# Move the MLP pre-norm's per-token scale from the rows before the up-projection to the outputs of the down-projection, with a new schedule for the post-norm, transposes and first up units

A Trainium2 kernel in raw Bass, reviewed for correctness before it was run.

## The reference

~~~python
import jax, jax.numpy as jnp
from jax import lax
import numpy as np
import math
D_MODEL = 2048
BATCH = 1
SEQ = 256
DEPTH = 1
CHUNK = 64
D_MIX = D_MODEL
D_A = D_MIX // 2
D_B = D_MIX - D_A
GROUP_DIM = 64
N_GROUPS_A = D_A // GROUP_DIM
N_GROUPS_B = D_B // GROUP_DIM
CONV_A_WIDTH = 3
CONV_B_WIDTH = 31
D_IN = 3 * D_A + 2 * D_B
D_FF = 4 * D_MODEL
EPS = 1e-6
def rms_norm(x, gain):
    xf = x.astype(jnp.float32)
    y = xf * lax.rsqrt(jnp.mean(xf * xf, axis=-1, keepdims=True) + EPS)
    return (y * gain.astype(jnp.float32)).astype(x.dtype)
def layer_norm(x, gain, bias):
    xf = x.astype(jnp.float32)
    mu = jnp.mean(xf, axis=-1, keepdims=True)
    var = jnp.mean(jnp.square(xf - mu), axis=-1, keepdims=True)
    y = (xf - mu) * lax.rsqrt(var + EPS)
    return (y * gain.astype(jnp.float32) + bias.astype(jnp.float32)).astype(x.dtype)
def causal_dwconv(u, w):
    k, c = w.shape
    return lax.conv_general_dilated(
        u, w[:, None, :].astype(u.dtype),
        window_strides=(1,),
        padding=[(k - 1, 0)],
        dimension_numbers=("NWC", "WIO", "NWC"),
        feature_group_count=c,
    )
def first_inputs(seed: int = 0) -> dict:
    key = jax.random.key(seed)
    ks = jax.random.split(key, 16)
    f32 = jnp.float32
    def normal(k, shape, scale):
        return jax.random.normal(k, shape, f32) * scale
    def gain(k, n):
        return jnp.ones((DEPTH, n), f32) + normal(k, (DEPTH, n), 0.02)
    return {
        "x": normal(ks[0], (BATCH, SEQ, D_MODEL), 1.0),
        "mix_pre_gain": gain(ks[1], D_MODEL),
        "w_in": normal(ks[2], (DEPTH, D_MODEL, D_IN), D_MODEL ** -0.5),
        "conv_a_w": normal(ks[3], (DEPTH, CONV_A_WIDTH, D_A), CONV_A_WIDTH ** -0.5),
        "conv_b_w": normal(ks[4], (DEPTH, CONV_B_WIDTH, D_B), CONV_B_WIDTH ** -0.5),
        "conv_b_bias": normal(ks[5], (DEPTH, D_B), 0.02),
        "ln_b_gain": gain(ks[6], D_B),
        "ln_b_bias": normal(ks[7], (DEPTH, D_B), 0.02),
        "w_out": normal(ks[8], (DEPTH, D_MIX, D_MODEL), D_MIX ** -0.5),
        "mix_post_gain": gain(ks[9], D_MODEL),
        "mlp_pre_gain": gain(ks[10], D_MODEL),
        "w_up": normal(ks[11], (DEPTH, D_MODEL, D_FF), D_MODEL ** -0.5),
        "w_down": normal(ks[12], (DEPTH, D_FF, D_MODEL), D_FF ** -0.5),
        "mlp_post_gain": gain(ks[13], D_MODEL),
    }
def first_block(x, mix_pre_gain, w_in, conv_a_w, conv_b_w, conv_b_bias, ln_b_gain,
              ln_b_bias, w_out, mix_post_gain, mlp_pre_gain, w_up, w_down,
              mlp_post_gain):
    h = x
    for l in range(DEPTH):
        u = rms_norm(h, mix_pre_gain[l])
        p = jnp.einsum("bsd,de->bse", u, w_in[l])
        b_gate, c_gate, v_a, val_b, gate_b = jnp.split(
            p, [D_A, 2 * D_A, 3 * D_A, 3 * D_A + D_B], axis=-1)
        y_a = b_gate * causal_dwconv(c_gate * v_a, conv_a_w[l])
        g = val_b * jax.nn.sigmoid(gate_b)
        g = causal_dwconv(g, conv_b_w[l]) + conv_b_bias[l].astype(g.dtype)
        y_b = jax.nn.silu(layer_norm(g, ln_b_gain[l], ln_b_bias[l]))
        mixed = jnp.concatenate([y_a, y_b], axis=-1)
        o = jnp.einsum("bse,ed->bsd", mixed, w_out[l])
        h = h + rms_norm(o, mix_post_gain[l])
        m = rms_norm(h, mlp_pre_gain[l])
        z = jnp.square(jax.nn.relu(jnp.einsum("bsd,df->bsf", m, w_up[l])))
        z = jnp.einsum("bsf,fd->bsd", z, w_down[l])
        h = h + rms_norm(z, mlp_post_gain[l])
    return h
DEPTH_2 = 2
N_A_LAYERS = DEPTH_2 // 2
N_B_LAYERS = DEPTH_2 - N_A_LAYERS
RMS_EPS = 1e-6
E_A = D_MODEL
POOL_WINDOWS = (2, 4, 8, 16)
N_POOL_GROUPS = len(POOL_WINDOWS)
POOL_GROUP_DIM = E_A // N_POOL_GROUPS
HEAD_DIM = 128
HEADS_PER_GROUP = D_MODEL // HEAD_DIM
DILATED_PAIRS = ((128, 1), (512, 4), (2048, 16))
N_DIL_GROUPS = len(DILATED_PAIRS)
E_B = HEADS_PER_GROUP * HEAD_DIM
ROPE_THETA = 10000.0
NEG_INF = -1e30
def rmsnorm(x, g):
    xf = x.astype(jnp.float32)
    inv = lax.rsqrt(jnp.mean(xf * xf, axis=-1, keepdims=True) + RMS_EPS)
    return (xf * inv).astype(x.dtype) * g
def rope_tables(seq):
    inv_freq = 1.0 / (ROPE_THETA ** (jnp.arange(0, HEAD_DIM, 2, dtype=jnp.float32) / HEAD_DIM))
    ang = jnp.arange(seq, dtype=jnp.float32)[:, None] * inv_freq[None, :]
    return jnp.cos(ang), jnp.sin(ang)
def apply_rope(t, cos, sin):
    tf = t.astype(jnp.float32)
    t1, t2 = tf[..., : HEAD_DIM // 2], tf[..., HEAD_DIM // 2:]
    c, s = cos[None, :, None, :], sin[None, :, None, :]
    return jnp.concatenate([t1 * c - t2 * s, t2 * c + t1 * s], axis=-1).astype(t.dtype)
def multiscale_causal_pool(u):
    b, s, _ = u.shape
    u4 = u.reshape(b, s, N_POOL_GROUPS, POOL_GROUP_DIM)
    csum = jnp.cumsum(u4.astype(jnp.float32), axis=1)
    csum = jnp.concatenate([jnp.zeros_like(csum[:, :1]), csum], axis=1)
    win = jnp.asarray(POOL_WINDOWS, dtype=jnp.int32)
    t1 = jnp.arange(1, s + 1, dtype=jnp.int32)[:, None]
    lower = jnp.maximum(t1 - win[None, :], 0)
    c_lo = csum[:, lower, jnp.arange(N_POOL_GROUPS)[None, :], :]
    count = jnp.minimum(t1, win[None, :]).astype(jnp.float32)
    mean = (csum[:, 1:] - c_lo) / count[None, :, :, None]
    return (mean - u4.astype(jnp.float32)).astype(u.dtype)
def dilated_window_attention(q, k, v, window, dilation):
    b, s, h, hd = q.shape
    d = dilation
    nb = window // dilation
    m = s // d
    nblk = -(-m // nb)
    m_pad = nblk * nb
    def residues(t):
        return t.reshape(b, m, d, h, hd).transpose(0, 2, 3, 1, 4)
    qr, kr, vr = residues(q), residues(k), residues(v)
    qb = jnp.pad(qr, ((0, 0), (0, 0), (0, 0), (0, m_pad - m), (0, 0))).reshape(b, d, h, nblk, nb, hd)
    kv_pad = ((0, 0), (0, 0), (0, 0), (nb, m_pad - m), (0, 0))
    kp = jnp.pad(kr, kv_pad).reshape(b, d, h, nblk + 1, nb, hd)
    vp = jnp.pad(vr, kv_pad).reshape(b, d, h, nblk + 1, nb, hd)
    kb = jnp.concatenate([kp[:, :, :, :-1], kp[:, :, :, 1:]], axis=4)
    vb = jnp.concatenate([vp[:, :, :, :-1], vp[:, :, :, 1:]], axis=4)
    scores = jnp.einsum('bdhnqc,bdhnkc->bdhnqk', qb, kb).astype(jnp.float32) * (1.0 / math.sqrt(hd))
    r_idx = jnp.arange(nb)[:, None]
    c_idx = jnp.arange(2 * nb)[None, :]
    band = (c_idx >= r_idx) & (c_idx <= r_idx + nb)
    blk = jnp.arange(nblk)[:, None, None]
    mask = band[None] & (blk * nb + c_idx[None] >= nb)
    scores = jnp.where(mask[None, None, None], scores, NEG_INF)
    lse = jax.nn.logsumexp(scores, axis=-1)
    p = jnp.exp(scores - lse[..., None]).astype(v.dtype)
    out = jnp.einsum('bdhnqk,bdhnkc->bdhnqc', p, vb)
    out = out.reshape(b, d, h, m_pad, hd)[:, :, :, :m]
    lse = lse.reshape(b, d, h, m_pad)[:, :, :, :m]
    out = out.transpose(0, 3, 1, 2, 4).reshape(b, s, h, hd)
    lse = lse.transpose(0, 3, 1, 2).reshape(b, s, h)
    return out, lse
def second_inputs(seed: int = 0) -> dict:
    key = jax.random.key(seed)
    ks = jax.random.split(key, 13)
    f32 = jnp.float32
    x = jax.random.normal(ks[0], (BATCH, SEQ, D_MODEL), f32)
    norm_a = 1.0 + 0.1 * jax.random.normal(ks[1], (N_A_LAYERS, D_MODEL), f32)
    w_in_a = jax.random.normal(ks[2], (N_A_LAYERS, D_MODEL, 2 * E_A), f32) * D_MODEL ** -0.5
    w_grp_a = jax.random.normal(ks[3], (N_A_LAYERS, N_POOL_GROUPS, POOL_GROUP_DIM, POOL_GROUP_DIM), f32) * POOL_GROUP_DIM ** -0.5
    scale_a = 1.0 + 0.1 * jax.random.normal(ks[4], (N_A_LAYERS, E_A), f32)
    w_out_a = jax.random.normal(ks[5], (N_A_LAYERS, E_A, D_MODEL), f32) * E_A ** -0.5
    norm_kv = 1.0 + 0.1 * jax.random.normal(ks[6], (D_MODEL,), f32)
    w_k = jax.random.normal(ks[7], (D_MODEL, E_B), f32) * D_MODEL ** -0.5
    w_v = jax.random.normal(ks[8], (D_MODEL, E_B), f32) * D_MODEL ** -0.5
    norm_b = 1.0 + 0.1 * jax.random.normal(ks[9], (N_B_LAYERS, D_MODEL), f32)
    w_in_b = jax.random.normal(ks[10], (N_B_LAYERS, D_MODEL, N_DIL_GROUPS * E_B + E_B), f32) * D_MODEL ** -0.5
    w_out_b = jax.random.normal(ks[11], (N_B_LAYERS, E_B, D_MODEL), f32) * E_B ** -0.5
    norm_f = 1.0 + 0.1 * jax.random.normal(ks[12], (D_MODEL,), f32)
    return {"x": x, "norm_a": norm_a, "w_in_a": w_in_a, "w_grp_a": w_grp_a, "scale_a": scale_a,
            "w_out_a": w_out_a, "norm_kv": norm_kv, "w_k": w_k, "w_v": w_v, "norm_b": norm_b,
            "w_in_b": w_in_b, "w_out_b": w_out_b, "norm_f": norm_f}
def second_block(x, norm_a, w_in_a, w_grp_a, scale_a, w_out_a, norm_kv, w_k, w_v, norm_b, w_in_b, w_out_b, norm_f):
    b, s, _ = x.shape
    cos, sin = rope_tables(s)
    k_shared = None
    v_shared = None
    for layer in range(DEPTH_2):
        if layer < N_A_LAYERS:
            i = layer
            hdn = rmsnorm(x, norm_a[i])
            proj = hdn @ w_in_a[i]
            u, gate = proj[..., :E_A], proj[..., E_A:]
            pooled = multiscale_causal_pool(u)
            y = jnp.einsum('bsgc,gcd->bsgd', pooled, w_grp_a[i]).reshape(b, s, E_A) * scale_a[i]
            x = x + (y * jax.nn.silu(gate)) @ w_out_a[i]
            if layer == N_A_LAYERS - 1:
                kv_in = rmsnorm(x, norm_kv)
                k_shared = apply_rope((kv_in @ w_k).reshape(b, s, HEADS_PER_GROUP, HEAD_DIM), cos, sin)
                v_shared = (kv_in @ w_v).reshape(b, s, HEADS_PER_GROUP, HEAD_DIM)
        else:
            i = layer - N_A_LAYERS
            hdn = rmsnorm(x, norm_b[i])
            proj = hdn @ w_in_b[i]
            q_all = proj[..., : N_DIL_GROUPS * E_B].reshape(b, s, N_DIL_GROUPS, HEADS_PER_GROUP, HEAD_DIM)
            gate = proj[..., N_DIL_GROUPS * E_B:]
            outs = []
            lses = []
            for g, (window, dilation) in enumerate(DILATED_PAIRS):
                q = apply_rope(q_all[:, :, g], cos, sin)
                o_g, lse_g = dilated_window_attention(q, k_shared, v_shared, window, dilation)
                outs.append(o_g)
                lses.append(lse_g)
            alpha = jax.nn.softmax(jnp.stack(lses, axis=0), axis=0)
            merged = jnp.sum(alpha[..., None].astype(x.dtype) * jnp.stack(outs, axis=0), axis=0)
            merged = merged.reshape(b, s, E_B)
            x = x + (merged * jax.nn.silu(gate)) @ w_out_b[i]
    return rmsnorm(x, norm_f)
def setup_inputs(seed=0):
    out = dict(first_inputs(seed))
    for name, value in second_inputs(seed + 1).items():
        if name != "x":
            out[name + "_2"] = value
    return out
def reference(
    x, mix_pre_gain, w_in, conv_a_w, conv_b_w, conv_b_bias, ln_b_gain, ln_b_bias, w_out,
    mix_post_gain, mlp_pre_gain, w_up, w_down, mlp_post_gain, norm_a_2, w_in_a_2, w_grp_a_2,
    scale_a_2, w_out_a_2, norm_kv_2, w_k_2, w_v_2, norm_b_2, w_in_b_2, w_out_b_2, norm_f_2,
):
    x = first_block(
        x, mix_pre_gain, w_in, conv_a_w, conv_b_w, conv_b_bias, ln_b_gain, ln_b_bias, w_out,
        mix_post_gain, mlp_pre_gain, w_up, w_down, mlp_post_gain,
    )
    return second_block(
        x, norm_a_2, w_in_a_2, w_grp_a_2, scale_a_2, w_out_a_2, norm_kv_2, w_k_2, w_v_2,
        norm_b_2, w_in_b_2, w_out_b_2, norm_f_2,
    )
_drawn_inputs = setup_inputs
def setup_inputs(seed=0):
    import zlib
    import numpy as np
    out = dict(_drawn_inputs(seed))
    spreads = {}
    factors = {'conv_b_bias': 2.733,
     'ln_b_gain': 5.51,
     'ln_b_bias': 6.906,
     'mix_post_gain': 3.548,
     'mlp_pre_gain': 4.074,
     'mlp_post_gain': 4.588,
     'norm_kv_2': 4.753,
     'norm_b_2': 4.571}
    for name, (base, spread) in spreads.items():
        noise = np.random.default_rng([zlib.crc32(name.encode()), seed]).standard_normal(out[name].shape)
        drawn = base * np.exp(spread * noise) if base else spread * noise
        out[name] = __import__('jax').numpy.asarray(drawn.astype(out[name].dtype))
    for name, factor in factors.items():
        out[name] = (out[name] * factor).astype(out[name].dtype)
    return out
~~~

## The kernel before

This version passed the check below.

Parts that the change does not touch are left out, as marked.

~~~python
from contextlib import ExitStack
import numpy as np
import concourse.bass as bass
from concourse import mybir
from concourse.alu_op_type import AluOpType as ALU
F32 = mybir.dt.float32
F32R = mybir.dt.float32r
ACT = mybir.ActivationFunctionType
AX_X = mybir.AxisListType.X
P = 128
TOKENS = 256
HALVES = TOKENS // P
D = 2048
KT = D // P
D_A = D // 2
TILES_A = D_A // P
D_FF = 4 * D
CONV_A = 3
CONV_B = 31
EPS = 1e-6
ROOT = D ** -0.5
HEADS = D // P
GROUPS = 3
DILATIONS = (1, 4, 16)
REACH = 128
SCORE_SCALE = 1.0 / float(P) ** 0.5
POOL_WINDOWS = (2, 4, 8, 16)
N_POOL = len(POOL_WINDOWS)
POOL_PAD = 16
BANK = 512
UNIT = 1024
RAW_SLOTS = 4
SPLIT_SLOTS = 8
NARROW = 256
WIDE = 512
SUPER = 1024
SUPERS = D_FF // SUPER
Z_TILES = SUPER // P
PIECES = [slice(c, c + WIDE) for c in range(0, D, WIDE)]
EARLY = 3
LATE = 1
BEGUN = {"up": ((0, 4, 1, 2, 3), (5,)), "pool": ((0, 4, 1, 2), (3,))}
TURNS_OF_KEYS = ((0, 4), (0, 7), (1, 0), (1, 1))
MASKED = -1e30
TAPS_OUT = 15
CONV_OPS = 3 * TAPS_OUT
CONV_UNITS = 16
TAP_SLOTS = 4
ROW_CONV_B = 0
ROW_CONV_A = ROW_CONV_B + CONV_B
ROW_BIAS_B = ROW_CONV_A + CONV_A
ROW_LN_GAIN = ROW_BIAS_B + 1
ROW_LN_BIAS = ROW_LN_GAIN + 1
ROW_SCALE = ROW_LN_BIAS + 1
ROWS = ROW_SCALE + 2
# ... lines 56 to 73 left out
class Aside:
# ... lines 75 to 78 left out
    def begin(self, steps):
        next(steps)
        self.left.append(steps)
    def step(self):
        while self.left:
            try:
# ... lines 85 to 108 left out
def build(nc, t, out):
    ctx = ExitStack()
    with ctx:
        def sb(name, shape, dt=F32):
            return ctx.enter_context(nc.sbuf_tensor(name, shape, dt))
        signals = []
        def signal(name):
            signals.append(Signal(ctx.enter_context(nc.semaphore(name))))
# ... lines 117 to 126 left out
        feature = early[:, 0:TILES_A * ROWS].rearrange("p (a b) -> p a b", a=TILES_A)
        mean_ones = early[:, TILES_A * ROWS:]
        pt_buf = early[:, 0:3 * P]
        gain_columns = early[:, TILES_A * ROWS:TILES_A * ROWS + 2 * KT]
        rope = sb("rope", [P, 2, TOKENS])
        masks = sb("masks", [P, 2, GROUPS * P], mybir.dt.bfloat16)
        counts = sb("counts", [P, N_POOL, POOL_PAD])
        eps = sb("eps", [P, 1])
        minus_half = sb("minus_half", [P, 1])
        sumsq = sb("sumsq", [P, HALVES, 8])
        rstd = sb("rstd", [P, HALVES])
        soft = sb("soft", [P, HALVES, 4])
        scratch = sb("scratch", [P, 4096 + P])
        partial = sb("partial", [P, 2, BANK])
        value = sb("value", [P, 2, BANK])
        banks = ctx.enter_context(nc.psum_tensor("job_banks", [P, 4, BANK], F32))
        aux = ctx.enter_context(nc.psum_tensor("aux_banks", [P, 4, BANK], F32))
        raw_ready = [signal(f"raw_ready{i}") for i in range(RAW_SLOTS)]
        vectors_ready = signal("vectors_ready")
        const_ready = signal("const_ready")
        gains_ready = signal("gains_ready")
        ident_ready = signal("ident_ready")
        x_ready = [signal(f"x_ready{i}") for i in range(HALVES)]
        row_ready = [signal(f"row_ready{i}") for i in range(2)]
        spilled = [signal(f"residual_spilled{i}") for i in range(HALVES)]
# ... lines 152 to 172 left out
        gate_scaled = signal("gate_scaled")
        centred_squared = signal("centred_squared")
        deviation = signal("deviation")
        exped = signal("exped")
        weighed = signal("weighed")
        pt_copied = signal("pt_copied")
        low_done = signal("low_done")
        x_low = signal("x_low")
        gathered = signal("gathered")
        taken = signal("taken")
        consts_made = signal("consts_made")
        mean_square = signal("mean_square")
        row_scaled = signal("row_scaled")
        features_made = signal("features_made")
        pads_made = signal("pads_made")
        g_made = signal("g_made")
        conv_b_done = signal("conv_b_done")
        conv_a_done = signal("conv_a_done")
        layer_normed = signal("layer_normed")
        product = signal("product")
        residual_added = signal("residual_added")
        pooled = signal("pooled")
        rotated = signal("rotated")
        softened = signal("softened")
        half_made = signal("half_made")
# ... lines 198 to 250 left out
                job.pair = 2
            else:
                job.pair = turns % 2
                turns += 1
            banks_of = [2 * job.pair, 2 * job.pair + 1]
            if job.direct:
                job.bank = banks_of[(group_jobs.index(job) if job in group_jobs else (turns - 1) // 2) % 2]
                banks_of = [job.bank]
            job.before = [in_bank[bank] for bank in banks_of] if job not in ended else [None, None]
            for part, bank in enumerate(banks_of):
                in_bank[bank] = (job, part)
            job.freed = [(taken if job.wide else gathered, (job.id, part)) for part in (0, 1)]
        for job in ended + proj:
            job.freed = [(squared, (job.id, half)) for half in (0, 1)]
        for job in down[0] + vals:
            job.freed = [(kept, (job.id, half)) for half in (0, 1)]
        for i in range(pairs):
            if i > 0:
                mix_b[2 * i].freed = [(squashed, ("gate_b", i))]
                mix_b[2 * i + 1].freed = [(g_made, i)]
            mix_a[3 * i].freed = [(kept, ("c", i))]
            mix_a[3 * i + 1].freed = [(product, ("cv", i))]
            mix_a[3 * i + 2].freed = [(product, ("y_a", i))]
        for i, job in enumerate(group_jobs):
            job.freed = [(product, ("grp", i))]
# ... lines 276 to 315 left out
        def column(row, j):
            return feature[:, j, row:row + 1]
        def bank_at(bank):
            return banks[:, bank, :] if bank < 4 else aux[:, bank - 2, :]
        def pair_of(job):
# ... lines 321 to 325 left out
        def there(e, job):
            e.wait_ge(*(unit_used.at(job.last) if job.direct else gathered.at((job.id, 0))))
        def part_of(job):
            return partial[:, job.pair, :].rearrange("p (f n) -> p f n", f=2)
        def value_of(job):
            return value[:, job.pair, :].rearrange("p (f n) -> p f n", f=2)
        def parts_of_x(buf, kts, halves):
            toks = slice(halves[0] * P, (halves[-1] + 1) * P)
            return bufs[buf][:, kts, 0, toks], bufs[buf][:, kts, 1, toks]
        BOTH = (0, 1)
# ... lines 336 to 350 left out
        def sync(e):
# ... lines 352 to 413 left out
            for half in range(HALVES):
                for c in (2, 0, 3, 1):
                    cols = PIECES[c]
                    e.wait_ge(*(finished if c < 2 else row_scaled).at(("final", half, c)))
                    e.dma_start(out_v[:, half, cols], wide_rows[:, half, cols]).then_inc(*stored.inc("out", by=16))
            e.wait_ge(*stored.at("out"))
        def tensor(e):
# ... lines 421 to 431 left out
            def direct_unit(job, buf, first, u, comes):
# ... lines 433 to 440 left out
                for k in range(job.per_unit):
# ... lines 442 to 445 left out
                    for f in range(2):
# ... lines 447 to 449 left out
                        made = e.matmul(o[:, f, :], wl[:, k, cols], xh, start=False,
                                        stop=kt == job.tiles - 1 and f == 1)
                made.then_inc(*unit_used.inc(n))
            def narrow_unit(job, buf, first, u, halves, low_halves, comes):
                n = job.at + u
                s = n % SPLIT_SLOTS
# ... lines 456 to 480 left out
                if halves[-1] == 1:
                    made.then_inc(*unit_used.inc(n))
            def narrow(job, buf, comes, first=0):
                for u in range(job.count):
# ... lines 485 to 488 left out
                    aside.step()
            def narrow_by_half(two, buf, comes, between, after=None):
                def low_later(job, u):
                    return job is two[1] or u >= job.count - LATE
# ... lines 493 to 497 left out
                for job in two:
# ... lines 499 to 501 left out
                    if after is not None and job is two[0]:
                        after()
            def first_pass(two, buf, comes, order):
                for i in order:
                    job, u = two[i // two[0].count], i % two[0].count
                    narrow_unit(job, buf, 0, u, (0,), (), comes)
                    aside.step()
            def second_pass(two, buf, comes, begun):
                for j, job in enumerate(two):
                    for u in range(job.count):
                        halves = (1,) if j * job.count + u in begun else BOTH
                        narrow_unit(job, buf, 0, u, halves, BOTH, comes)
                        aside.step()
            def narrow_past_norm(two, name):
                turns = turned(name, 1, 1, 2, (name, 0))
                next(turns)
                soon, last = BEGUN[name]
                first_pass(two, "a", by_four(name), soon)
                next(turns)
                first_pass(two, "a", by_four(name), last)
                run_all(turns)
                second_pass(two, "a", by_four(name), soon + last)
            def wide_unit(job, buf, first, u, half, opens, closes, comes):
                n = job.at + u
                s = n % SPLIT_SLOTS
                wh = high[:, s, :].rearrange("p (k n) -> p k n", n=WIDE)
# ... lines 528 to 542 left out
            def wide(job, buf, comes, first=0, opens=True, closes=True):
                for u in range(job.count):
                    made = wide_unit(job, buf, first, u, 0, opens, closes, comes)
                    if u == job.count - 1:
                        made.then_inc(*unit_used.inc(("half", job.id)))
                    made = wide_unit(job, buf, first, u, 1, opens, closes, comes)
                    made.then_inc(*unit_used.inc(job.at + u))
                    aside.step()
            def wide_by_half(jobs, buf, comes, first, after_first):
                for half in range(HALVES):
                    for job in jobs:
                        for u in range(job.count):
                            made = wide_unit(job, buf, first, u, half, True, True, comes)
                            if half == 1:
                                made.then_inc(*unit_used.inc(job.at + u))
                                aside.step()
                            elif u == job.count - 1:
                                made.then_inc(*unit_used.inc(("half", job.id)))
                    if half == 0:
                        aside.begin(after_first())
            def turned(name, half, pause, each=1, before=None):
                for _ in range(pause):
                    yield
                n = wide_rows[:, half, :]
                for c in range(len(PIECES)):
                    e.wait_ge(*row_scaled.at((name, half, c)))
                    if before is not None:
                        x_there((*before, c))
# ... lines 571 to 574 left out
                    if pause and (c + 1) % each == 0:
                        yield
            def by_four(name):
                return lambda k, h: (name, h, k // 4)
            e.wait_ge(*ident_ready.at("ident"))
# ... lines 580 to 617 left out
                    x_there(("mix", 1, 2))
                    e.wait_ge(*features_made.at("features"))
                wide(job, "b", mixed_comes, 0, True, False)
            aside.finish()
            for job in ended:
                wide(job, "b", mixed_comes, TILES_A, False, True)
            def add_normed(name, half, pause):
                yield from turned(name, half, pause, 2)
            def first_rows():
                e.wait_ge(*layer_normed.at(("centred", 1)))
                e.wait_ge(*deviation.at("sqrt"))
                e.wait_ge(*squared.at((ended[2].id, 1)))
                yield from turned("up", 0, 7, 2)
            wide_by_half(proj, "b", mixed_comes, 0, first_rows)
            aside.finish()
            narrow_past_norm(up[0][0:2], "up")
            for job in up[0][2:]:
                narrow(job, "a", by_four("up"))
            def z_comes(s):
                return lambda k, h: ("z", s, (k % Z_TILES) // 2)
            for s in range(1, SUPERS):
                for job in up[s]:
                    narrow(job, "a", by_four("up"))
                for job in down[s - 1]:
                    wide(job, "b", z_comes(s - 1), ((s - 1) % 2) * Z_TILES)
            s, first = SUPERS - 1, ((SUPERS - 1) % 2) * Z_TILES
            for job in down[s][:-2]:
                wide(job, "b", z_comes(s), first)
# ... lines 646 to 666 left out
            for half in range(HALVES):
                for u in range(vals[0].count):
                    made = wide_unit(vals[0], "a", 0, u, half, True, True, by_four("keys"))
                    if half == 1:
                        made.then_inc(*unit_used.inc(vals[0].at + u))
                    elif u == vals[0].count - 1:
                        made.then_inc(*unit_used.inc(("half", vals[0].id)))
                    if (half, u) in TURNS_OF_KEYS:
                        next(turns)
# ... lines 676 to 680 left out
            def attend(head):
# ... lines 682 to 711 left out
                if head == 0:
                    e.wait_ge(*kept.at((vals[-1].id, 1)))
                e.matmul(aux[:, 3, 0:TOKENS], wide_rows[:, 0, cols], pt_buf[:, 0:2 * P], start=True, stop=False)
                made = e.matmul(aux[:, 3, P:2 * P], wide_rows[:, 1, cols], pt_buf[:, 2 * P:3 * P],
# ... lines 716 to 740 left out
        def scalar(e):
# ... lines 742 to 801 left out
            def layer_norm():
# ... lines 803 to 817 left out
                for i in range(pairs):
# ... lines 819 to 823 left out
                    e.wait_ge(*normed.at(2 * i + 1))
                    e.activation(squares[:, two, :], conv[:, two, :], ACT.Tanh, scale=0.5).then_inc(
                        *squashed.inc(("y_b", i)))
                    if i:
# ... lines 828 to 854 left out
            for i in range(pairs):
# ... lines 856 to 862 left out
                else:
                    e.wait_ge(*pads_made.at("cv"))
                e.activation(gate_tanh, of_job(gate), ACT.Tanh, scale=0.5).then_inc(*squashed.inc(("gate_b", i)))
                units_of(val)
                if not val.direct:
# ... lines 868 to 870 left out
            for i in range(pairs):
# ... lines 872 to 874 left out
                if i:
                    e.wait_ge(*x_low.at(("y_a", i - 1)))
                e.activation(cvpad[:, :, CONV_A - 1:], of_job(c_job), ACT.Copy).then_inc(*kept.inc(("c", i)))
                units_of(v_job)
                for n in range(b_job.at, b_job.last + 1):
                    freed(n)
                    if n == b_job.at:
                        e.wait_ge(*product.at(("cv", i)))
                        for f in range(2):
                            e.activation(conv3[:, f, :], cvpad[:, f, 0:TOKENS], ACT.Copy,
                                         scale=column(ROW_CONV_A, 2 * i + f)).then_inc(*conv_begun.inc(("a", i, f)))
                e.wait_ge(*product.at(("y_a", i)))
                split(("y_a", i), "b", slice(2 * i, 2 * i + 2), BOTH, conv3)
            for job in begun:
                units_of(job)
            aside.finish()
            def take_normed(c, job, half):
                e.wait_ge(*taken.at((job.id, half)))
                part_there(half)
                squares_of([(job.id, half), ("o", c, half)], half, c, bank_at(2 * job.pair + half), partial[:, half, :])
                part_free[half] = (squared, (job.id, half))
            for c, job in enumerate(ended):
                units_of(job)
                take_normed(c, job, 0)
                take_normed(c, job, 1)
            def sums_of_squares(name, half):
                n, h = wide_rows[:, half, :], resid[:, half, :]
                for c, cols in enumerate(PIECES):
                    e.wait_ge(*residual_added.at((name, half, c)))
                    squares_of([(name, half, c)], half, c, h[:, cols], n[:, cols])
            after = proj[0].at + SPLIT_SLOTS
            take_normed(3, proj[0], 0)
            highs(after)
            sums_of_squares("up", 0)
            highs(after + 3)
            e.wait_ge(*unit_used.at(mix_a[-1].last))
            turned_piece("up", 0, 0)
            turned_piece("up", 0, 1)
            highs(after + 4)
            take_normed(3, proj[0], 1)
            turned_piece("up", 0, 2)
            turned_piece("up", 0, 3)
            sums_of_squares("up", 1)
            highs(after + 5)
            for c in range(len(PIECES)):
                turned_piece("up", 1, c)
            def take_up(s, c, free):
                job, k = up[s][c], (s % 2) * Z_TILES + 2 * c
                part(job)
                e.wait_ge(*product.at(("z", s, c)))
                if c == 0:
                    e.wait_ge(*unit_used.at(free))
                split(("z", s, c), "b", slice(k, k + 2), BOTH, value_of(job))
            def take_down(s, c, half):
                job, dst = down[s][c], wide_rows[:, half, PIECES[c]]
                if s == 0:
                    e.wait_ge(*unit_used.at(("half", job.id) if half == 0 else job.last))
                    e.activation(dst, banks[:, 2 * job.pair + half, :], ACT.Copy).then_inc(*kept.inc((job.id, half)))
                if s == SUPERS - 1:
                    e.wait_ge(*taken.at((job.id, half)))
                    part_there(half)
                    squares_of([("down", half, c)], half, c, dst, partial[:, half, :])
                    part_free[half] = (squared, ("down", half, c))
            highs(after + 6)
            take_up(0, 0, proj[-1].last)
            units_of(up[0][0])
            for c in range(1, len(up[0])):
                units_of(up[0][c])
                take_up(0, c, proj[-1].last)
            for s in range(1, SUPERS):
                for c, job in enumerate(up[s]):
                    units_of(job)
                    take_up(s, c, down[s - 2][-1].last if s > 1 else proj[-1].last)
                for c, job in enumerate(down[s - 1]):
                    units_of(job)
                    take_down(s - 1, c, 0)
                    take_down(s - 1, c, 1)
            s = SUPERS - 1
            for c in range(2):
                units_of(down[s][c])
                take_down(s, c, 0)
                take_down(s, c, 1)
# ... lines 957 to 963 left out
            highs(after + 3)
            e.wait_ge(*unit_used.at(up[s][-1].last))
            turned_piece("pool", 0, 0)
            turned_piece("pool", 0, 1)
# ... lines 968 to 975 left out
            for i, job in enumerate(pool_u):
# ... lines 977 to 981 left out
                if j == 0:
                    e.wait_ge(*(x_low.at(("pooled", g - 1)) if g else pads_made.at("pool")))
                e.activation(u_buf[:, 2 * j:2 * j + 2, POOL_PAD:], value_of(job), ACT.Copy).then_inc(
                    *kept.inc(("u", i)))
                if j == jobs_g - 1:
                    e.wait_ge(*pooled.at(("early", g)))
                    if g == 0:
                        e.wait_ge(*unit_used.at(down[-1][-1].last))
                    other = sum_a if (POOL_WINDOWS[g].bit_length() - 1) % 2 == 0 else sum_b
                    split(("pooled", g), "b", slice(g * tiles_g, (g + 1) * tiles_g), BOTH, other[:, :, POOL_PAD:])
                if i == 0:
                    units_of(job)
            for kind, i, job in gates_and_groups:
# ... lines 995 to 1004 left out
                e.wait_ge(*gathered.at((job.id, 0)))
                e.activation(dst, value_of(job), ACT.Tanh, scale=0.5).then_inc(*squashed.inc(("pool_gate", i)))
                e.wait_ge(*product.at(("pool_gate", i)))
                for j in (2 * i, 2 * i + 1):
                    e.activation(silu_gate[:, j, :], silu_gate[:, j, :], ACT.Copy,
                                 scale=column(ROW_SCALE + j // TILES_A, j % TILES_A)).then_inc(*gate_scaled.inc(j))
            def take_added(name, c, half):
                e.wait_ge(*taken.at((order_of(name)[c].id, half)))
                part_there(half)
                squares_of([(name, c, half)], half, c, resid[:, half, PIECES[c]], partial[:, half, :])
# ... lines 1015 to 1034 left out
            e.wait_ge(*gains_turned.at("gains"))
            e.activation(gain_columns, aux[:, 0, 0:2 * KT], ACT.Copy).then_inc(*gains_kept.inc("gains"))
            e.wait_ge(*gains_kept.at("gains"))
            for c, job in enumerate(proj_a[:-1]):
# ... lines 1039 to 1157 left out
        def vector(e):
# ... lines 1159 to 1296 left out
            for i in range(pairs):
                gate, val = mix_b[2 * i:2 * i + 2]
                units_of(gate)
                if i == 0:
                    e.wait_ge(*features_turned.at("features"))
                    f = aux[:, 3, 0:TILES_A * ROWS].rearrange("p (a b) -> p a b", a=TILES_A)
                    for lo, hi, scale in ((ROW_CONV_B, ROW_CONV_A, 0.5), (ROW_CONV_A, ROW_SCALE, 1.0),
                                          (ROW_SCALE, ROWS, 0.5)):
                        e.tensor_scalar(feature[:, :, lo:hi], f[:, :, lo:hi], scale, None, ALU.mult).then_inc(
                            *features_made.inc("features"))
                    e.wait_ge(*row_scaled.at(("mix", 1, 3)))
                    e.memset(gpad[:, :, 0:CONV_B - 1], 0.0).then_inc(*pads_made.inc("g"))
                    e.wait_ge(*pads_made.at("g"))
# ... lines 1310 to 1334 left out
            for i in range(pairs):
                c_job, v_job, b_job = mix_a[3 * i:3 * i + 3]
                units_of(c_job)
                units_of(v_job)
                e.wait_ge(*kept.at(("c", i)))
                there(e, v_job)
                e.tensor_tensor(cvpad[:, :, CONV_A - 1:], cvpad[:, :, CONV_A - 1:], of_job(v_job),
# ... lines 1342 to 1355 left out
            aside.finish()
            def take_normed(c, job, half):
                e.wait_ge(*unit_used.at(("half", job.id) if half == 0 else job.last))
                if c == 0 and half == 0:
                    e.wait_ge(*row_ready[0].at("mix_post"))
                    e.wait_ge(*x_high.at(("y_b", pairs - 1)))
                e.tensor_tensor(wide_rows[:, half, PIECES[c]], bank_at(2 * job.pair + half), rows[0][:, PIECES[c]],
                                ALU.mult).then_inc(*taken.inc((job.id, half)))
            for c, job in enumerate(ended):
                units_of(job)
                take_normed(c, job, 0)
                take_normed(c, job, 1)
            def add_normed(name, half, summed, meanwhile, last=None):
                n, h = wide_rows[:, half, :], resid[:, half, :]
                mean_squares((name, "post"), half, summed)
                meanwhile()
                e.wait_ge(*rstd_made.at(((name, "post"), half)))
                for c, cols in enumerate(PIECES):
                    own = n[:, cols] if last is None or c < 3 else last
                    e.scalar_tensor_tensor(h[:, cols], own, rstd[:, half:half + 1], h[:, cols],
                                           ALU.mult, ALU.add).then_inc(*residual_added.inc((name, half, c)))
            def turned_piece(name, half, c):
                split((name, half, c), "a", four(c), (half,), aux[:, c, :].rearrange("p (k n) -> p k n", n=P))
            def norm_last_rows(name, gain, after):
                scale_rows(name, 1, 1, gain)
                turned_piece(name, 1, 0)
                lows(after + 1)
                turned_piece(name, 1, 1)
                lows(after + 2)
                turned_piece(name, 1, 2)
                turned_piece(name, 1, 3)
            after = proj[0].at + SPLIT_SLOTS
            take_normed(3, proj[0], 0)
            add_normed("up", 0, ("o", 3, 0), lambda: None)
            lows(after)
            mean_squares("up", 0, ("up", 0, 3))
            scale_rows("up", 0, 1, "mlp_pre")
            lows(after + 1)
            turned_piece("up", 0, 0)
            take_normed(3, proj[0], 1)
            add_normed("up", 1, ("o", 3, 1), lambda: turned_piece("up", 0, 1))
            turned_piece("up", 0, 2)
            mean_squares("up", 1, ("up", 1, 3))
            turned_piece("up", 0, 3)
            norm_last_rows("up", "mlp_pre", after)
            def take_up(s, c):
                job, k = up[s][c], (s % 2) * Z_TILES + 2 * c
                gather(job)
                v = value_of(job)
                e.wait_ge(*gathered.at((job.id, 0)))
                e.scalar_tensor_tensor(v, v, 0.0, v, ALU.max, ALU.mult).then_inc(*product.inc(("z", s, c)))
                e.wait_ge(*product.at(("z", s, c)))
                split(("z", s, c), "b", slice(k, k + 2), BOTH, v)
                value_free[job.pair] = (x_low, ("z", s, c))
            def add_down(s, c, half):
                job, dst = down[s][c], wide_rows[:, half, PIECES[c]]
                if s > 0:
                    e.wait_ge(*unit_used.at(("half", job.id) if half == 0 else job.last))
                    before = down[s - 1][c]
                    freed, event = before.freed[half]
                    e.wait_ge(*freed.at(event))
                    e.tensor_tensor(dst, dst, banks[:, 2 * job.pair + half, :], ALU.add).then_inc(
                        *taken.inc((job.id, half)))
            def scale_down(s, c, half):
                dst = wide_rows[:, half, PIECES[c]]
                if s == SUPERS - 1:
                    e.wait_ge(*squared.at(("down", half, c)))
                    e.wait_ge(*row_ready[0].at("mlp_post"))
                    e.tensor_tensor(dst, dst, rows[0][:, PIECES[c]], ALU.mult).then_inc(
                        *product.inc(("down", half, c)))
            def take_down(s, c, half):
                add_down(s, c, half)
                scale_down(s, c, half)
            lows(after + 6)
            take_up(0, 0)
            units_of(up[0][0])
            for c in range(1, len(up[0])):
                units_of(up[0][c])
                take_up(0, c)
            for s in range(1, SUPERS):
                for c, job in enumerate(up[s]):
                    units_of(job)
                    take_up(s, c)
                for c, job in enumerate(down[s - 1]):
                    units_of(job)
                    take_down(s - 1, c, 0)
                    take_down(s - 1, c, 1)
            s = SUPERS - 1
            for c in range(2):
                units_of(down[s][c])
                take_down(s, c, 0)
                take_down(s, c, 1)
# ... lines 1448 to 1458 left out
            add_down(s, 3, 1)
            e.wait_ge(*taken.at((down[s][3].id, 1)))
            e.tensor_tensor(value[:, 1, :], wide_rows[:, 1, PIECES[3]], rows[0][:, PIECES[3]], ALU.mult).then_inc(
                *product.inc(("down", 1, 3)))
            e.wait_ge(*product.at(("down", 1, 3)))
# ... lines 1464 to 1468 left out
            def window_means(g, window):
                src, shift, spare = u_buf, 1, [sum_a, sum_b]
                e.wait_ge(*kept.at(("u", (g + 1) * jobs_g - 1)))
                if g:
                    e.wait_ge(*x_low.at(("pooled", g - 1)))
# ... lines 1474 to 1486 left out
                divisors = counts[:, g, :].unsqueeze(1).to_broadcast([P, tiles_g, POOL_PAD])
                e.tensor_tensor(other[:, :, soon], src[:, :, soon], divisors, ALU.mult).then_inc(
                    *pooled.inc(("divided", g)))
                e.wait_ge(*pooled.at(("divided", g)))
                e.tensor_tensor(other[:, :, soon], other[:, :, soon], u_buf[:, :, soon], ALU.subtract).then_inc(
                    *pooled.inc(("early", g)))
                e.wait_ge(*pooled.at(("early", g)))
                split(("pooled", g), "b", slice(g * tiles_g, (g + 1) * tiles_g), BOTH, other[:, :, POOL_PAD:])
            lows(after + 6)
            for i, job in enumerate(pool_u):
                if i > 0:
                    units_of(job)
                else:
                    e.wait_ge(*row_scaled.at(("pool", 1, 3)))
                    for b in trio:
                        e.memset(b[:, :, 0:POOL_PAD], 0.0).then_inc(*pads_made.inc("pool"))
                gather(job)
                value_free[job.pair] = (kept, ("u", i))
                if i % jobs_g == jobs_g - 1:
                    if i // jobs_g == 0:
                        e.wait_ge(*pads_made.at("pool"))
                    window_means(i // jobs_g, POOL_WINDOWS[i // jobs_g])
                if i == 0:
                    units_of(job)
            for kind, i, job in gates_and_groups:
# ... lines 1512 to 1525 left out
                e.wait_ge(*squashed.at(("pool_gate", i)))
                e.scalar_tensor_tensor(dst, dst, 1.0, value_of(job), ALU.add, ALU.mult).then_inc(
                    *product.inc(("pool_gate", i)))
                value_free[job.pair] = (product, ("pool_gate", i))
# ... lines 1530 to 1606 left out
            def attend(head):
# ... lines 1608 to 1610 left out
                for half in range(HALVES):
# ... lines 1612 to 1621 left out
                    e.wait_ge(*softened.at(("max", head, half)))
                    e.tensor_scalar(st[:, 1:2], st[:, 0:1], -1.0, None, ALU.mult).then_inc(
                        *softened.inc(("negated", head, half)))
                for half in range(HALVES):
                    st, w = soft[:, half, :], weights_of(half)[:, 0, :]
                    e.wait_ge(*exped.at((head, half)))
                    e.reciprocal(st[:, 3:4], st[:, 2:3]).then_inc(*softened.inc(("inverse", head, half)))
                    for g in range(1, GROUPS):
                        if g > 1:
# ... lines 1631 to 1677 left out
            def take_gained(c, half):
                cols = PIECES[c]
                take_added(proj_b[c], c, half)
                e.wait_ge(*taken.at((proj_b[c].id, half)))
                e.tensor_tensor(wide_rows[:, half, cols], resid[:, half, cols], rows[0][:, cols], ALU.mult).then_inc(
                    *product.inc(("final", half, c)))
            def final_norm(half):
                mean_squares("final", half, ("x_b", 3, half))
                e.wait_ge(*rstd_made.at(("final", half)))
                for c in (2, 3):
                    n = wide_rows[:, half, PIECES[c]]
                    e.wait_ge(*product.at(("final", half, c)))
                    e.tensor_scalar(n, n, rstd[:, half:half + 1], None, ALU.mult).then_inc(
                        *row_scaled.inc(("final", half, c)))
            e.wait_ge(*reloaded.at("x"))
            e.wait_ge(*row_ready[0].at("norm_f"))
            e.wait_ge(*attended.at(HEADS - 1))
            for c, job in enumerate(proj_b[:-1]):
                units_of(job)
                take_gained(c, 0)
                take_gained(c, 1)
            take_gained(3, 0)
            final_norm(0)
            units_of(proj_b[-1])
            take_gained(3, 1)
            final_norm(1)
        def gpsimd(e):
            e.memset(minus_half[:, :], -0.5).then_inc(*half_made.inc("half"))
            e.wait_ge(*half_made.at("half"))
            for name, half in (("mix", 0), ("mix", 1), (("up", "post"), 0), ("up", 0), (("up", "post"), 1), ("up", 1),
                               (("pool", "post"), 0), ("pool", 0), (("pool", "post"), 1), ("pool", 1),
                               ("keys", 0), ("keys", 1), ("final", 0), ("final", 1)):
                e.wait_ge(*mean_square.at((name, half)))
                e.tensor_tensor(rstd[:, half:half + 1], sumsq[:, half, 7:8], minus_half[:, 0:1], ALU.pow).then_inc(
                    *rstd_made.inc((name, half)))
        for program in (sync, tensor, scalar, vector, gpsimd):
            program(Counting())
        for s in signals:
            s.count, s.counted = 0, True
        block = ctx.enter_context(nc.Block())
        block.sync(sync)
        block.scalar(scalar)
# ... lines 1720 to 1722 left out
_INS = ["x", "mix_pre_gain", "w_in", "conv_a_w", "conv_b_w", "conv_b_bias", "ln_b_gain", "ln_b_bias", "w_out",
# ... lines 1724 to 1744 left out
def kernel(**inputs):
# ... lines 1746 to 1751 left out
    for name, a in given.items():
        arrays[f"in_{name}"] = a
        tensors[name] = nc.dram_tensor(f"in_{name}", a.shape, mybir.dt.from_np(a.dtype), kind="ExternalInput").ap()
    tensors["residual"] = nc.dram_tensor("residual", (TOKENS, D), F32).ap()
    out = nc.dram_tensor("out_0", (1, TOKENS, D), F32, kind="ExternalOutput").ap()
# ... lines 1757 to 1760 left out
~~~

## The change

The up-projection feeds relu squared, so a positive per-token factor r on its input becomes r² on its output and passes through the linear down-projection. The rows sent to the up matmuls therefore carry only the `mlp_pre` gain. The inverse mean square is computed later, beside the first up jobs, and multiplied in when the down banks are evacuated. This takes a reduction and a GpSimd power off the path between the mixing projection and the MLP, so the transposes can start one unit earlier and be woven more finely into the first up job.

~~~diff
--- before.py
+++ after.py
@@ -38,9 +38,9 @@
 Z_TILES = SUPER // P
 PIECES = [slice(c, c + WIDE) for c in range(0, D, WIDE)]
 EARLY = 3
 LATE = 1
-BEGUN = {"up": ((0, 4, 1, 2, 3), (5,)), "pool": ((0, 4, 1, 2), (3,))}
+BEGUN = {"up": ((0, 1, 2), (3,)), "pool": ((0, 4, 1, 2), (3,))}
 TURNS_OF_KEYS = ((0, 4), (0, 7), (1, 0), (1, 1))
 MASKED = -1e30
 TAPS_OUT = 15
 CONV_OPS = 3 * TAPS_OUT
@@ -135,8 +135,9 @@
         minus_half = sb("minus_half", [P, 1])
         sumsq = sb("sumsq", [P, HALVES, 8])
         rstd = sb("rstd", [P, HALVES])
         soft = sb("soft", [P, HALVES, 4])
+        inv_square = sb("inverse_mean_square", [P, HALVES])
         scratch = sb("scratch", [P, 4096 + P])
         partial = sb("partial", [P, 2, BANK])
         value = sb("value", [P, 2, BANK])
         banks = ctx.enter_context(nc.psum_tensor("job_banks", [P, 4, BANK], F32))
@@ -181,8 +182,9 @@
         gathered = signal("gathered")
         taken = signal("taken")
         consts_made = signal("consts_made")
         mean_square = signal("mean_square")
+        inv_square_made = signal("inverse_mean_square_made")
         row_scaled = signal("row_scaled")
         features_made = signal("features_made")
         pads_made = signal("pads_made")
         g_made = signal("g_made")
@@ -259,9 +261,9 @@
             job.before = [in_bank[bank] for bank in banks_of] if job not in ended else [None, None]
             for part, bank in enumerate(banks_of):
                 in_bank[bank] = (job, part)
             job.freed = [(taken if job.wide else gathered, (job.id, part)) for part in (0, 1)]
-        for job in ended + proj:
+        for job in ended:
             job.freed = [(squared, (job.id, half)) for half in (0, 1)]
         for job in down[0] + vals:
             job.freed = [(kept, (job.id, half)) for half in (0, 1)]
         for i in range(pairs):
@@ -511,8 +513,23 @@
                     for u in range(job.count):
                         halves = (1,) if j * job.count + u in begun else BOTH
                         narrow_unit(job, buf, 0, u, halves, BOTH, comes)
                         aside.step()
+            def narrow_past_rows(two, name):
+                turns = turned(name, 1, 1, 1, (name, 0))
+                next(turns)
+                soon, last = BEGUN[name]
+                first_pass(two, "a", by_four(name), soon)
+                next(turns)
+                first_pass(two, "a", by_four(name), last)
+                next(turns)
+                for j, job in enumerate(two):
+                    for u in range(job.count):
+                        halves = (1,) if j * job.count + u in soon + last else BOTH
+                        narrow_unit(job, "a", 0, u, halves, BOTH, by_four(name))
+                        aside.step()
+                        if j == 0 and u < 2:
+                            next(turns)
             def narrow_past_norm(two, name):
                 turns = turned(name, 1, 1, 2, (name, 0))
                 next(turns)
                 soon, last = BEGUN[name]
@@ -626,12 +643,12 @@
             def first_rows():
                 e.wait_ge(*layer_normed.at(("centred", 1)))
                 e.wait_ge(*deviation.at("sqrt"))
                 e.wait_ge(*squared.at((ended[2].id, 1)))
-                yield from turned("up", 0, 7, 2)
+                yield from turned("up", 0, 6, 2)
             wide_by_half(proj, "b", mixed_comes, 0, first_rows)
             aside.finish()
-            narrow_past_norm(up[0][0:2], "up")
+            narrow_past_rows(up[0][0:2], "up")
             for job in up[0][2:]:
                 narrow(job, "a", by_four("up"))
             def z_comes(s):
                 return lambda k, h: ("z", s, (k % Z_TILES) // 2)
@@ -896,29 +913,30 @@
             for c, job in enumerate(ended):
                 units_of(job)
                 take_normed(c, job, 0)
                 take_normed(c, job, 1)
+            def square_last(half):
+                job = proj[0]
+                e.wait_ge(*unit_used.at(("half", job.id) if half == 0 else job.last))
+                part_there(half)
+                squares_of([(job.id, half), ("o", 3, half)], half, 3, bank_at(2 * job.pair + half), partial[:, half, :])
+                part_free[half] = (squared, (job.id, half))
             def sums_of_squares(name, half):
                 n, h = wide_rows[:, half, :], resid[:, half, :]
                 for c, cols in enumerate(PIECES):
                     e.wait_ge(*residual_added.at((name, half, c)))
                     squares_of([(name, half, c)], half, c, h[:, cols], n[:, cols])
             after = proj[0].at + SPLIT_SLOTS
-            take_normed(3, proj[0], 0)
-            highs(after)
-            sums_of_squares("up", 0)
+            square_last(0)
             highs(after + 3)
             e.wait_ge(*unit_used.at(mix_a[-1].last))
-            turned_piece("up", 0, 0)
-            turned_piece("up", 0, 1)
+            for c in range(len(PIECES)):
+                turned_piece("up", 0, c)
+            square_last(1)
             highs(after + 4)
-            take_normed(3, proj[0], 1)
-            turned_piece("up", 0, 2)
-            turned_piece("up", 0, 3)
-            sums_of_squares("up", 1)
-            highs(after + 5)
             for c in range(len(PIECES)):
                 turned_piece("up", 1, c)
+            highs(after + 5)
             def take_up(s, c, free):
                 job, k = up[s][c], (s % 2) * Z_TILES + 2 * c
                 part(job)
                 e.wait_ge(*product.at(("z", s, c)))
@@ -928,9 +946,11 @@
             def take_down(s, c, half):
                 job, dst = down[s][c], wide_rows[:, half, PIECES[c]]
                 if s == 0:
                     e.wait_ge(*unit_used.at(("half", job.id) if half == 0 else job.last))
-                    e.activation(dst, banks[:, 2 * job.pair + half, :], ACT.Copy).then_inc(*kept.inc((job.id, half)))
+                    e.wait_ge(*inv_square_made.at(half))
+                    e.activation(dst, banks[:, 2 * job.pair + half, :], ACT.Copy,
+                                 scale=inv_square[:, half:half + 1]).then_inc(*kept.inc((job.id, half)))
                 if s == SUPERS - 1:
                     e.wait_ge(*taken.at((job.id, half)))
                     part_there(half)
                     squares_of([("down", half, c)], half, c, dst, partial[:, half, :])
@@ -940,8 +960,10 @@
             units_of(up[0][0])
             for c in range(1, len(up[0])):
                 units_of(up[0][c])
                 take_up(0, c, proj[-1].last)
+                if c < 3:
+                    sums_of_squares("up", c - 1)
             for s in range(1, SUPERS):
                 for c, job in enumerate(up[s]):
                     units_of(job)
                     take_up(s, c, down[s - 2][-1].last if s > 1 else proj[-1].last)
@@ -1384,21 +1406,40 @@
                 lows(after + 2)
                 turned_piece(name, 1, 2)
                 turned_piece(name, 1, 3)
             after = proj[0].at + SPLIT_SLOTS
-            take_normed(3, proj[0], 0)
-            add_normed("up", 0, ("o", 3, 0), lambda: None)
+            def post_norm(half):
+                job = proj[0]
+                mean_squares(("up", "post"), half, ("o", 3, half))
+                e.tensor_tensor(wide_rows[:, half, PIECES[3]], bank_at(2 * job.pair + half), rows[0][:, PIECES[3]],
+                                ALU.mult).then_inc(*taken.inc((job.id, half)))
+                e.wait_ge(*taken.at((job.id, half)))
+                e.wait_ge(*row_ready[1].at("mlp_pre"))
+                e.wait_ge(*rstd_made.at((("up", "post"), half)))
+            def next_rows(half, c):
+                n, h, cols = wide_rows[:, half, :], resid[:, half, :], PIECES[c]
+                e.scalar_tensor_tensor(h[:, cols], n[:, cols], rstd[:, half:half + 1], h[:, cols],
+                                       ALU.mult, ALU.add).then_inc(*residual_added.inc(("up", half, c)))
+                e.wait_ge(*residual_added.at(("up", half, c)))
+                e.tensor_tensor(n[:, cols], h[:, cols], rows[1][:, cols], ALU.mult).then_inc(
+                    *row_scaled.inc(("up", half, c)))
+            post_norm(0)
+            for c in range(len(PIECES)):
+                next_rows(0, c)
             lows(after)
-            mean_squares("up", 0, ("up", 0, 3))
-            scale_rows("up", 0, 1, "mlp_pre")
+            for c in range(len(PIECES)):
+                turned_piece("up", 0, c)
             lows(after + 1)
-            turned_piece("up", 0, 0)
-            take_normed(3, proj[0], 1)
-            add_normed("up", 1, ("o", 3, 1), lambda: turned_piece("up", 0, 1))
-            turned_piece("up", 0, 2)
-            mean_squares("up", 1, ("up", 1, 3))
-            turned_piece("up", 0, 3)
-            norm_last_rows("up", "mlp_pre", after)
+            post_norm(1)
+            next_rows(1, 0)
+            next_rows(1, 1)
+            turned_piece("up", 1, 0)
+            next_rows(1, 2)
+            turned_piece("up", 1, 1)
+            next_rows(1, 3)
+            turned_piece("up", 1, 2)
+            lows(after + 2)
+            turned_piece("up", 1, 3)
             def take_up(s, c):
                 job, k = up[s][c], (s % 2) * Z_TILES + 2 * c
                 gather(job)
                 v = value_of(job)
@@ -1413,10 +1454,10 @@
                     e.wait_ge(*unit_used.at(("half", job.id) if half == 0 else job.last))
                     before = down[s - 1][c]
                     freed, event = before.freed[half]
                     e.wait_ge(*freed.at(event))
-                    e.tensor_tensor(dst, dst, banks[:, 2 * job.pair + half, :], ALU.add).then_inc(
-                        *taken.inc((job.id, half)))
+                    e.scalar_tensor_tensor(dst, banks[:, 2 * job.pair + half, :], inv_square[:, half:half + 1], dst,
+                                           ALU.mult, ALU.add).then_inc(*taken.inc((job.id, half)))
             def scale_down(s, c, half):
                 dst = wide_rows[:, half, PIECES[c]]
                 if s == SUPERS - 1:
                     e.wait_ge(*squared.at(("down", half, c)))
@@ -1431,8 +1472,14 @@
             units_of(up[0][0])
             for c in range(1, len(up[0])):
                 units_of(up[0][c])
                 take_up(0, c)
+                if c > 1:
+                    half = c - 2
+                    mean_squares("up", half, ("up", half, 3))
+                    e.wait_ge(*mean_square.at(("up", half)))
+                    e.reciprocal(inv_square[:, half:half + 1], sumsq[:, half, 7:8]).then_inc(
+                        *inv_square_made.inc(half))
             for s in range(1, SUPERS):
                 for c, job in enumerate(up[s]):
                     units_of(job)
                     take_up(s, c)
@@ -1703,9 +1750,9 @@
             final_norm(1)
         def gpsimd(e):
             e.memset(minus_half[:, :], -0.5).then_inc(*half_made.inc("half"))
             e.wait_ge(*half_made.at("half"))
-            for name, half in (("mix", 0), ("mix", 1), (("up", "post"), 0), ("up", 0), (("up", "post"), 1), ("up", 1),
+            for name, half in (("mix", 0), ("mix", 1), (("up", "post"), 0), (("up", "post"), 1),
                                (("pool", "post"), 0), ("pool", 0), (("pool", "post"), 1), ("pool", 1),
                                ("keys", 0), ("keys", 1), ("final", 0), ("final", 1)):
                 e.wait_ge(*mean_square.at((name, half)))
                 e.tensor_tensor(rstd[:, half:half + 1], sumsq[:, half, 7:8], minus_half[:, 0:1], ALU.pow).then_inc(
~~~

## The check

The check is the build for the chip, then a run in the instruction-level simulator with its race detector on. The run must end, and the outputs must be finite and agree with the reference within bounds. The ways it can end:

A. it passes
B. a data race: two accesses to the same memory (SBUF, PSUM or DRAM) that nothing orders, a PSUM bank conflict among them
C. a semaphore race: a wait that different increments can meet, or an increment or clear that is not ordered with a wait and can change what the wait sees
D. deadlock or hang: instructions wait on each other for ever, whether the build finds the cycle, the simulator stops, or the run times out
E. NaN or inf turns up in an output or on the way
F. wrong values: finite, but they differ from the reference by more than the check allows
G. a read of memory that was never written or still holds another tile's data, or an access out of bounds
H. the build refuses the kernel: no space, an operand or instruction that the hardware rules do not allow, or a check of the builder such as low-precision accumulation
I. the chip stops the program with an error

## The review, before the run

**Algebra.** GpSimd's `rstd` is `sumsq[:, half, 7:8]` to the power -0.5, so slot 7 already holds mean square plus eps. `e.reciprocal(inv_square..., sumsq[:, half, 7:8])` is therefore r². It is applied at s = 0 as the Copy's `scale`, and at s > 0 as `(bank * inv_square) + dst`. All the visible supers go through these two functions. Down banks hold tokens on partitions, so a [P, 1] scalar is the right shape. Unnormalised rows have rms near 15, harmless in fp32.

**Projection bank.** The order of readers is reversed. Scalar's `square_last` reads after `unit_used`. Vector's `post_norm` reads after `mean_squares(..., ("o", 3, half))`, which follows that square. The last reader is now `taken`, and the change drops `proj` from the `squared` override, so `freed` falls to the default `taken`. The two reads are ordered, so there is no bank collision of the kind the Trainium skill's PSUM page describes. While half 0 is read, TensorE writes the other bank.

**wide_rows.** `next_rows` waits on `residual_added` before overwriting `n`, which closes both the read of `h` and the reuse of `n`. `sums_of_squares` now dumps squares over rows that TensorE transposes. Scalar runs it only after its own eight `turned_piece("up", ...)` calls, each consuming a finished transpose. The later `take_down` Copy waits for `inv_square_made`, which follows those squares.

**sumsq, rstd, inv_square.**
- Scalar's new squares wait for `residual_added`, which follows `rstd_made` for the post norm, so the old sums have been consumed.
- The reciprocal waits for `mean_square`. Vector's later read of `inv_square` is ordered through scalar's `kept`, so the same-engine read-after-write that the skill's VectorE page warns of is covered.
- Squares for "down" come after `inv_square_made`.
- The two ("up", half) entries leave GpSimd's list; the cumulative counts still match for the pool entries.

**Trip counts.** `len(up[0])` is 1024/256 = 4. Scalar squares halves 0 and 1 at c = 1 and 2; vector reduces them at c = 2 and 3. Vector never waits for a scalar step that needs a later vector step.

**Generators.** `turned("up", 0, 6, 2)` spends one pause at `begin` and five after u = 0 to 4. It turns pieces 0 and 1 after u = 5 and pieces 2 and 3 after u = 6. Those need `row_scaled("up", 0, c)`, which depends on half 0 of the projection only. `narrow_past_rows` calls `next` five times: one pause and four pieces, with no StopIteration.

**Deadlock trace.** `highs(after + 3)` needs projection units 0 to 3 of half 1, issued before the first transpose wait. `highs(after + 4)` needs the raw slot freed by `lows(after)`, which precedes vector's `post_norm(1)`. For half 1:
- Piece 0 and piece 1 rows are ready before vector's `turned_piece("up", 1, 0)`.
- Unit 0 then needs only that piece.
- Piece 2's rows follow, then unit 1, then piece 3.
- `lows(after + 2)` precedes the last piece; unit 3's low comes from `lows(after + 6)`.

No cycle appears.

**Accumulation.** Job 0 with all four units begun on half 0 already occurs in the pool schedule. Job 1 with both halves from u = 0 is the ordinary narrow pattern. `unit_used` fires once per unit, when half 1 is included.

**Operands and space.** `scalar_tensor_tensor` has one PSUM tensor input. ACT.Copy with a column scale is already used for the convolution. The new tile is 8 bytes per partition.

**Least trust.** The sync program is not shown. Vector now waits for `row_ready[1].at("mlp_pre")` before `lows(after)` rather than after it. If that row were queued behind raw unit `after + 4`, it would hang. Loads through `after + 3` need no new vector work, so a place right behind them would not cause this hang. The events on which reuse of both row buffers would naturally wait, `taken` and `row_scaled`, still exist and still follow the last reads.

Chances: A 86%, B 4%, C 1%, D 4%, E 0.5%, F 2%, G 0.5%, H 1.5%, I 0.5%.

Forecast: A.

## The result

The version passed the check. It also gave the right result on a Trainium2 chip.

## Which parts matter

Each of these was run through the same check:

- the change without its part at lines 906 to 932 (from `take_normed(3, proj[0], 0)`) of the kernel before: deadlocked ("DeadlockException: Deadlock detected! / simulate(): machine quiescent with 50 timeline(s) still parked — deadlock: /   core 0 I-11129: parked on DeviceAcquire { device: Engine { engine: PE, component: WAIT_STAGE }, role: OTHER, parts: DeviceParts { mask: 65535, mode: 0 } }")

## Why

**Algebra.** The rows for the up-projection now carry only the `mlp_pre` gain. A positive per-token factor r passes through relu squared as r², and the down-projection is linear in it. `sumsq[:, half, 7:8]` is what GpSimd raises to -0.5 to get r, so `e.reciprocal(inv_square[:, half:half + 1], sumsq[:, half, 7:8])` gives r². It is applied to every down bank: as the Copy's `scale` at s = 0, and by `scalar_tensor_tensor` with `ALU.mult, ALU.add` at s > 0. Leaving one super unscaled would have given finite wrong values (not run). A wrong power on every bank alike, such as r, would be hard to see in the values, because the reference's `rms_norm(z, mlp_post_gain[l])` divides out a per-token factor except for the effect of `EPS` (not run).

**Order on the projection bank.** This is the riskiest place, and the one the partial run tests. In the old order, vector multiplied the bank and signalled `taken`, and scalar squared it afterwards. In the new order, scalar's `square_last` waits on `unit_used` and squares. Vector's `post_norm` calls `mean_squares(("up", "post"), half, ("o", 3, half))`, and only then reads the bank and signals `taken`.

The run with lines 906 to 932 left as they were deadlocked. In code order:
- Scalar's `take_normed(3, proj[0], 0)` first has `e.wait_ge(*taken.at((job.id, half)))`, and after it the `squares_of` that signals `("o", 3, 0)`.
- Vector's `post_norm(0)` first has `mean_squares`, and after it the `tensor_tensor` that signals `taken`.

Scalar therefore waits for vector's later step, and vector for scalar's. TensorE then lacks the "up" rows, which agrees with the report of a parked PE. This reading takes `mean_squares` to wait for the square it is handed; its body is left out, and the message names only PE.

**Release of the bank.** Vector is now the last reader. `for job in ended:` no longer overrides `proj`, so its release falls to the default `taken`. Had `proj` stayed in that list, the bank would have counted as free after scalar's square. The next job in it could then have written while vector was still reading (not run; whether other waits would have held it off cannot be counted from the printed lines).

**Late sums of squares.** `sums_of_squares("up", half)` is handed slices of `wide_rows` for its squares, as before, but now after the rows that TensorE transposes have been put there. In scalar's program it comes after all eight `turned_piece("up", ...)` calls, which follow those transposes.

In the loop over `up[0]`, four jobs long, scalar sums halves 0 and 1 after `take_up` at c = 1 and 2. Vector reduces them after `take_up` at c = 2 and 3. If vector reduced half 0 before its own `take_up(0, 1)`, it would wait for a sum that scalar makes only after product `("z", 0, 1)`, and both would stop (not run).

**inv_square.** Scalar's Copy waits on `inv_square_made.at(half)`. Vector's first use at s = 1 waits on `kept` from that Copy, through `before.freed[half]`, so it too follows the reciprocal. Without scalar's wait, the Copy's place after the reciprocal would rest on waits made for other data, such as scalar's wait for product `("z", 1, c)`, which vector issues after both reciprocals (not run).

**Transpose turns.** `turned("up", 1, 1, 1, ("up", 0))` yields five times: one pause and four pieces. `narrow_past_rows` calls `next` five times. Pieces 0 and 1 are turned before job 0's second pass, piece 2 after its unit 0, and piece 3 after its unit 1. Unit u needs piece u, so each is turned in time. Turning piece 1 only after unit 1 would have stopped TensorE on itself (not run).

**Not settled.** The single partial run removed scalar's new schedule and the s = 0 scale together. It shows that scalar's part must change along with vector's, but it tests neither the scale nor the other edits by themselves. The sync program's place for `mlp_pre` is left out; the pass shows only that it causes no hang.

## On a chip

The version gave the right result on a Trainium2 chip, so for that run little is left open. Two engines touching one PSUM bank and quadrant at the same moment raise an error and can corrupt data, as the Trainium skill's page "PSUM — Partial Sum Buffer" says; the check's race detector counts such a conflict among the data races. Here the semaphore order in the code rules that out for the projection bank, so far as the printed lines reach.

## The review in hindsight

The forecast was right. The deciding step was "The order of readers is reversed": the review followed both engines, found that the last reader had become `taken`, and matched this to the dropped `proj` override. The partial run touches the same place, since undoing scalar's side of the reversal deadlocks.

The review checked the trip counts of the late sums and the five `next` calls with numbers, and both hold on a recount.

Its remaining doubt was the wait on `row_ready[1].at("mlp_pre")`, now ahead of `lows(after)`. That was a fair doubt, because the sync program is left out, and the passing run closes it.

One real gap is small. The review stated as fact that vector reads after scalar's square, though the wait inside `mean_squares` is not printed. The parameter name `summed` and the old calls support it, and marking it as an inference would have been more exact.

## What to carry to other kernels

When a change reverses which of two engines reads a shared bank first, check both programs and the event that frees the bank as one unit. Here, leaving one engine's part in the old order deadlocked.

When a per-row scale is moved past later operations, work out its power at the new place and find every evacuation that must apply it. For work moved into a later loop, write down for each trip which engine's step must already have been issued on the other engine.
